# A change to a kernel

A Trainium2 kernel in raw Bass. Each change is traced through the code before it is run; then its result is given, and at the end why.

## The inputs

From the reference program:

~~~python
D_MODEL = 1024
BATCH = 1
SEQ = 512
DEPTH = 2
DEC_BATCH = 8
DEC_SEQ = 1
PAST_LEN = 2048
PAGE_SIZE = 128
EPS = 1e-5
ROPE_THETA = 10000.0
A_HEADS = 8
A_HEAD_DIM = 64
A_WIDTH = A_HEADS * A_HEAD_DIM
A_BRANCHES = ((128, 1), (512, 4), (2048, 16))
A_BUF = 2048
A_QBLOCK = 128
B_HEADS = 4
B_KEY_DIM = 64
B_VAL_DIM = 128
B_QK_WIDTH = B_HEADS * B_KEY_DIM
B_V_WIDTH = B_HEADS * B_VAL_DIM
B_GATE_RANK = 16
B_GATE_TAU = 16.0
B_CHUNK = 64
L0_SPLITS = (A_WIDTH, A_WIDTH, A_WIDTH, B_QK_WIDTH, B_QK_WIDTH, B_V_WIDTH, B_GATE_RANK, B_V_WIDTH)
L0_IN = A_WIDTH * 3 + B_QK_WIDTH * 2 + B_V_WIDTH * 2 + B_GATE_RANK
L0_MIX = A_WIDTH + B_V_WIDTH
C_INNER = 2 * D_MODEL
C_HEAD_DIM = 64
C_HEADS = C_INNER // C_HEAD_DIM
C_GROUPS = 8
C_STATE = 128
C_CONV = 4
C_CONV_DIM = C_INNER + 2 * C_GROUPS * C_STATE
C_CHUNK = 128
L1_IN = C_INNER + C_CONV_DIM + C_HEADS
DT_MIN = 1e-3
DT_MAX = 1e-1
D_FF = 4 * D_MODEL
kernel_name = 'dilated_gla_ssd_hybrid_step'
~~~

The reference program's inputs, by name, type and shape:

~~~text
x_prompt: float32 [1, 512, 1024]
x_sample: float32 [8, 1, 1024]
cache_win_k: float32 [1, 8, 2048, 8, 64]
cache_win_v: float32 [1, 8, 2048, 8, 64]
state_gla: float32 [1, 8, 4, 64, 128]
state_conv: float32 [1, 8, 3, 4096]
state_ssm: float32 [1, 8, 32, 64, 128]
norm_mix: float32 [2, 1024]
norm_mlp: float32 [2, 1024]
norm_final: float32 [1024]
w_in_ab: float32 [1, 1024, 3088]
w_gate_b: float32 [1, 16, 256]
b_gate_b: float32 [1, 256]
w_onorm_b: float32 [1, 128]
w_out_ab: float32 [1, 1024, 1024]
w_in_c: float32 [1, 1024, 6176]
conv_w: float32 [1, 4, 4096]
conv_b: float32 [1, 4096]
dt_bias: float32 [1, 32]
a_log: float32 [1, 32]
d_skip: float32 [1, 32]
w_gnorm_c: float32 [1, 2048]
w_out_c: float32 [1, 2048, 1024]
w_up: float32 [2, 1024, 4096]
w_down: float32 [2, 4096, 1024]
~~~

## The kernel

This version passes the check below. Parts that the changes do not touch are left out, as marked.

~~~python
from contextlib import ExitStack
import numpy as np
import concourse.bass as bass
from concourse import mybir
F32 = mybir.dt.float32
U32 = mybir.dt.uint32
ALU = mybir.AluOpType
ACT = mybir.ActivationFunctionType
AX = mybir.AxisListType.X
P = 128
D = 1024
DC = D // P
TP = 512
NB = 8
T = TP + NB
LO, HI = T // 2, T - T // 2
NT = TP // P
EPS = 1e-5
AH, AD = 8, 64
AW = AH * AD
HP = AW // P
WIN = 2048
BRANCHES = ((128, 1), (512, 4), (2048, 16))
NBR = len(BRANCHES)
# ... lines 25 to 30 stand in the diff
CI = 2048
CG, CHD, CN = 8, 64, 128
CJ = 4
# ... lines 34 to 36 left out
SCALE = AD ** -0.5
# ... lines 38 to 44 left out
SLOTS = 4
# ... lines 46 to 56 left out
T_ATT = 0
T_GATE = T_ATT + 3 * HP
T_GLA = T_GATE + 1
# ... lines 60 to 75 left out
READ = {"u2": 1, "u3": 2, "c22": 3, "c12": 4, "c21": 5}
# ... lines 77 to 106 left out
def build(nc, A):
    ctx = ExitStack()
    with ctx:
        sems = {}
        def sem(name):
            if name not in sems:
                sems[name] = ctx.enter_context(nc.semaphore(name))
            return sems[name]
        def sb(name, shape, dt=F32, stack=ctx):
            return stack.enter_context(nc.sbuf_tensor(name, shape, dt))
# ... lines 117 to 119 left out
        B = [ctx.enter_context(nc.psum_tensor(f"bank{i}", [P, 512], F32)) for i in range(8)]
        ring = sb("ring", [P, RING, DC, P])
        h = sb("h", [P, DC, T])
        hn = sb("hn", [P, DC, T])
# ... lines 124 to 137 left out
        rotm = sb("rotm", [P, P], stack=a)
        cos = sb("cos", [P, T], stack=a)
        sin = sb("sin", [P, T], stack=a)
# ... lines 141 to 152 stand in the diff
        samp = sb("samp", [NB, 3, AW], stack=a)
        gath = sb("gath", [P, 2, NBR, AW], stack=a)
        gprod = sb("gprod", [P, NBR, AW], stack=a)
        s3 = sb("s3", [P, NBR, NB * AH], stack=a)
# ... lines 157 to 169 stand in the diff
        rg = sb("rg", [P, BH, T], stack=a)
        b0 = ExitStack()
        qraw = sb("qraw", [P, T], stack=b0)
# ... lines 173 to 183 left out
        gt = sb("gt", [P, 6, T], stack=b1)
        vdiag = sb("vdiag", [NB, 2, NB, P], stack=b1)
        loga = sb("loga", [P, GP, T], stack=b1)
        latok = gprod[:, 0].rearrange("p (t k) -> p t k", k=P)
        bT = gprod[:, 1].rearrange("p (c t) -> p c t", c=NCH)
        decays = sb("decays", [P, 3, GP, NCH, CH], stack=b1)
        eb, enb, ee = (decays[:, i] for i in range(3))
        late_rows = flat(decays[:]).rearrange("p (s i d) -> p s i d", s=2, i=NBR)
# ... lines 192 to 197 stand in the diff
        gsamp = sb("gsamp", [NB, 3, P], stack=b1)
        att = sb("att", [P, 2, NT, P], stack=b1)
        gs0 = sb("gs0", [P, NB, P], stack=b1)
        b1.close()
        a.close()
        m = ExitStack()
        ssum = sb("ssum", [P, WSLOTS, 3, DC // 2, P], stack=m)
        p1c = sb("p1c", [P, LO], stack=m)
# ... lines 206 to 212 stand in the diff
        m.close()
        c = ExitStack()
        pg = sb("pg", [P, 2, 24], stack=c)
# ... lines 216 to 260 left out
        units_multiplied = sem("units_multiplied")
        copied = [sem("pair0_copied"), sem("pair1_copied")]
# ... lines 263 to 267 left out
        hn_ready = sem("hn_ready")
        caches_written = sem("caches_written")
        def lo(n):
            return B[2 * (n % 2)][:, 0:LO]
        def hi(n):
            return B[2 * (n % 2) + 1][:, 0:HI]
# ... lines 274 to 292 left out
        def _(sp):
# ... lines 294 to 297 left out
            for s in range(RING):
                load(s, s)
                if s == 1:
                    for name in FIRST_CONSTS:
                        sp.dma_start(const_tiles[name][:], A["consts"][name]).then_inc(consts_in, 16)
            for name in LATE_CONSTS:
                sp.dma_start(const_tiles[name][:], A["consts"][name]).then_inc(late_consts_in, 16)
# ... lines 305 to 324 left out
            for high, (cols, _) in enumerate(MATMULS):
                for first, end, scaled in ((0, 2, "y_scaled_vector"), (Y_SHARE, DC, "y_scaled_pool"),
# ... lines 327 to 329 left out
                    sp.dma_start(A["y"][:, first:end, cols], hn[:, first:end, cols]).then_inc(sem("y_written"), 16)
# ... lines 331 to 333 left out
        def _(pool):
# ... lines 335 to 345 left out
            def gather(n):
                kind, b = COPIES[n]
                if n >= SLOTS:
                    if n - SLOTS < NB:
                        pool.wait_ge(sem("keys_scored"), n - SLOTS + 1)
                    else:
                        pool.wait_ge(sem("values_mixed"), n - SLOTS + 1 - NB)
                for i, (w, d) in enumerate(BRANCHES):
                    pool.dma_start(slot[n % SLOTS][:, i], A["cache_" + kind][b, WIN - w:WIN:d]).then_inc(
                        sem(f"gathered{n % SLOTS}"), 16)
# ... lines 356 to 359 left out
            for hp in range(HP):
                pool.wait_ge(sem("rope_done"), 2 * hp + 2)
                pool.dma_start(A["pk"][hp], kr[:, 0:TP]).then_inc(sem("k_written"), 16)
                pool.wait_ge(copied[(T_ATT + 3 * hp + 2) % 2], turns_before(T_ATT + 3 * hp + 2) + 1)
# ... lines 364 to 367 left out
            pool.wait_ge(sem("o_copied"), AH)
# ... lines 369 to 371 left out
            for gp in range(GP):
# ... lines 373 to 375 left out
                else:
                    pool.wait_ge(sem("o_copied"), AH)
# ... lines 378 to 425 left out
            for high, (cols, _) in enumerate(MATMULS):
                pool.wait_ge(sem("last_root"), high + 1)
                for k in range(Y_SHARE, DC):
                    nc.gpsimd.tensor_tensor(hn[:, k, cols], hn[:, k, cols], rstd[:, cols], ALU.mult).then_inc(
# ... lines 430 to 435 left out
        def _(pe):
            mm = nc.tensor.matmul
            def unit(w, n, s, count, src, first=0, last=True, start=True, ready=None, blocks=range(DC), used=True,
                     between=None):
                pe.wait_ge(ring_in[s], count * 16)
                for cols, half in MATMULS:
                    for k in blocks:
                        if ready is not None:
                            pe.wait_ge(*ready(k, cols.start > 0))
                        x = mm(half(n), ring[:, s, k], src[:, first + k, cols],
# ... lines 446 to 449 left out
            def bank_free(n, more=0):
                if n >= 2:
                    pe.wait_ge(copied[n % 2], turns_before(n) + more)
            def norm(r, banks=B[4:6]):
                pe.wait_ge(squares_added, (r + 1) * DC)
                for bank, (cols, _) in zip(banks, MATMULS):
                    mm(bank[:, 0:cols.stop - cols.start], ones, rstd[:, cols], start=True, stop=True).then_inc(
# ... lines 457 to 462 left out
            def project():
# ... lines 464 to 471 left out
                unit(w, n, w % RING, w // RING + 1, hn,
                     ready=normed(0) if w == 0 else None)
            def gates():
                n = T_GATE
                bank_free(n)
# ... lines 477 to 483 stand in the diff
                    pe.wait_ge(copied[n % 2], turns_before(n) + 1)
                    if hp and not i:
                        pe.wait_ge(sem("pt_copied"), 2 * hp * len(PT_COPIES))
                    elif hp:
                        pe.wait_ge(sem("o_copied"), 2 * hp)
                    for j, cols in enumerate((slice(0, LO), slice(LO, T))):
                        x = mm(B[4 + 2 * i + j][:, 0:cols.stop - cols.start], rotm[:], raw[:, cols],
                               start=True, stop=True)
                    x.then_inc(sem("rotated"), 1)
            def to_tokens(hp):
                pe.wait_ge(sem("rope_done"), 2 * hp + 2)
                n = T_ATT + 3 * hp + 2
                pe.wait_ge(copied[n % 2], turns_before(n) + 1)
# ... lines 497 to 501 left out
            def scores(hp, e):
# ... lines 503 to 505 left out
                rows = slice(AD * e, AD * e + AD)
                for i, j in enumerate(ORDERS[e]):
# ... lines 508 to 511 left out
                    mm(B[4 + j][:, 0:(j + 1) * P], qr[rows, j * P:(j + 1) * P], kr[rows, 0:(j + 1) * P],
                       start=True, stop=True).then_inc(sem("scored"), 1)
            def mix_values(hp, e):
# ... lines 515 to 523 left out
                for kt in range(NT):
                    pe.wait_ge(sem("pt_copied"), hd * len(PT_COPIES) + min(kt, 2) + 1)
                    mm(B[7][AD * e:AD * e + AD, kt * P:TP], vtok[:, kt, AD * e:AD * e + AD],
                       pt[:, PT_AT[kt]:PT_AT[kt] + TP - kt * P], start=kt == 0, stop=kt == NT - 1,
                       skip_group_check=True).then_inc(sem("pv_done"), 1)
            def sample_q(b):
                if b < 2:
                    pe.wait_ge(sem("pt_copied"), AH * len(PT_COPIES))
# ... lines 532 to 534 left out
                mm(B[4 + b % 2][:, 0:AW], selb[:, b, :], samp[:, 0, :], start=True, stop=True).then_inc(
                    sem("sample_q_spread"), 1)
            def sample_rows():
                pe.wait_ge(sem("keys_scored"), NB)
                for i in range(NBR):
                    pe.transpose(B[6][0:NB * AH, i * P:(i + 1) * P], s3[:, i, :], ident[:])
                for i, bank in enumerate((4, 5, 7)):
                    x = mm(B[bank][0:NB * AH, 0:AW], rep[:], samp[:, i, :], start=True, stop=True)
                x.then_inc(sem("sample_tensor"), 1)
            def sample_cols():
                pe.wait_ge(sem("sample_vector"), 2)
                for i in range(NBR):
# ... lines 547 to 569 stand in the diff
                    pe.wait_ge(copied[T_GATE % 2], turns_before(T_GATE) + 1)
                    pe.wait_ge(sem("pt_copied"), AH * len(PT_COPIES))
                    pe.wait_ge(sem("o_copied"), AH)
                else:
                    pe.wait_ge(sem("gate_folded"), gp)
                for j, cols in enumerate((slice(0, LO), slice(LO, T))):
                    x = mm(B[6 + j][:, 0:cols.stop - cols.start], wgate[:, gp * P:(gp + 1) * P], glow[:, cols],
                           start=True, stop=True)
                x.then_inc(sem("gate_logits"), 1)
            def gate_turn(gp):
                pe.wait_ge(sem("gate_folded"), GP)
                pe.wait_ge(sem("loga_ready"), gp + 1)
                for t in range(NT):
                    x = pe.transpose(B[6][:, t * P:(t + 1) * P], loga[:, gp, t * P:(t + 1) * P], ident[:])
                x.then_inc(sem("loga_turned"), 1)
            def gate_sums(gp):
# ... lines 586 to 588 left out
                for t in range(NT):
                    x = mm(B[7][:, t * P:(t + 1) * P], latok[:, t, :], tri64[:], start=True, stop=True)
                x.then_inc(sem("gates_summed"), 1)
            def gla_tokens(gp):
# ... lines 593 to 598 left out
                for i in range(2):
                    n = T_GLA + 6 * gp + 2 + i
                    pe.wait_ge(copied[n % 2], turns_before(n) + 1)
# ... lines 602 to 608 left out
            def gla_att(gp):
                pe.wait_ge(sem("gla_tokens_ready"), gp + 1)
                for t in range(NT):
                    for e in range(2):
                        rows = slice(BK * e, BK * e + BK)
# ... lines 614 to 616 left out
                for ch in range(NCH):
                    for e in range(2):
                        rows = slice(CH * (ch % 2), CH * (ch % 2) + CH)
# ... lines 620 to 623 left out
            def gla_out(gp):
                pe.wait_ge(sem("gla_masked"), gp + 1)
                pe.wait_ge(sem("gla_chained"), gp + 1)
                for t in range(NT):
# ... lines 628 to 630 left out
                    for ch in (2 * t, 2 * t + 1):
                        for e in range(2):
                            rows = slice(BK * e, BK * e + BK)
                            if ch:
                                x = mm(B[6 + e][:, ch * CH:(ch + 1) * CH], gst[rows, ch, :],
                                       gt[rows, 0, ch * CH:(ch + 1) * CH], start=False, stop=ch % 2 == 1,
                                       skip_group_check=True)
                x.then_inc(sem("gla_out"), 1)
                for bh in range(2):
                    for e in range(2):
                        x = mm(B[4 + bh][BK * e:BK * e + BK, :], gsamp[:, 0, BK * e:BK * e + BK],
                               vdiag[:, e, 4 * bh:4 * bh + 4, :].rearrange("k b v -> k (b v)"), start=True, stop=True,
                               skip_group_check=True)
                x.then_inc(sem("gla_sample_kv"), 1)
            def gla_sample_out(gp):
                pe.wait_ge(sem("gla_stepped"), gp + 1)
                for b in range(NB):
                    for e in range(2):
                        rows = slice(BK * e, BK * e + BK)
                        x = mm(B[4 + e][:, b:b + 1], gs0[rows, b, :], qg[rows, gp, TP + b:TP + b + 1],
                               start=True, stop=True, skip_group_check=True)
                x.then_inc(sem("gla_sample_out"), 1)
            def gla_norm(gp):
                pe.wait_ge(sem("gla_squares"), 2 * gp + 2)
                for e in range(2):
                    for j, cols in enumerate((slice(0, LO), slice(LO, T))):
                        x = mm(B[4 + 2 * e + j][:, 0:cols.stop - cols.start], ones, gt[:, 2 + e, cols],
# ... lines 658 to 676 left out
                if b % 2:
                    project()
            sample_rows()
# ... lines 680 to 689 stand in the diff
            gate_sums(1)
            assert U_OUT0 % RING == 0
            def out_half(j, part):
                n, w = (T_OUT0, T_OUT0B)[part] + j, U_OUT0 + j
                bank_free(n)
                split = HP if j < DC // 2 else HP + 2
                if part == 0 and j == DC // 2:
                    pe.wait_ge(sem("gla_mixed"), 2)
                unit(w, n, w % RING, w // RING + 1, mixT, blocks=range(split) if part == 0 else range(split, DC),
                     used=part == 1)
# ... lines 700 to 739 left out
            def mlp(layer, r, base, t_before):
# ... lines 741 to 745 left out
                def may_start(m, n):
# ... lines 747 to 754 left out
                    if m == 4 and n == layer * QUADS:
                        for t in (t_before - 2, t_before - 1):
                            pe.wait_ge(copied[t % 2], turns_before(t) + 1)
# ... lines 758 to 894 left out
            mm(B[6][:, 2 * NT * CH_ALL:512], ones[0:NB], flat(sad), start=True, stop=True).then_inc(
# ... lines 896 to 946 left out
        def _(act):
            run = nc.scalar.activation
            tally = Tally(act)
            step = sem("act_step")
            for name in NORM_CONSTS:
                act.dma_start(const_tiles[name][:], A["consts"][name]).then_inc(norm_consts_in, 16)
            def squared(k):
                run(hn[:, k], h[:, k], ACT.Square).then_inc(squares, 1)
            def weigh_turns(r, t_written):
                for k in range(DC):
                    act.wait_ge(copied[(t_written + k) % 2], turns_before(t_written + k) + 1)
                    run(hn[:, k], h[:, k], ACT.Copy, scale=norms[:, r, k]).then_inc(hn_ready, 1)
# ... lines 959 to 970 left out
            def copy_turn(n, dst, units=None, scale=1.0):
                if units is not None:
                    act.wait_ge(units_multiplied, units)
                run(dst[:, 0:LO], lo(n), ACT.Copy, scale=scale).then_inc(step, 1)
                run(dst[:, LO:T], hi(n), ACT.Copy, scale=scale).then_inc(copied[n % 2], 1)
                tally.total[id(step)] = tally.total.get(id(step), 0) + 1
# ... lines 977 to 981 left out
            def copy_next():
                w = at[0]
                if w >= U_OUT0:
                    return
                at[0] += 1
                if w < U_GLA:
                    n, hp, i = T_ATT + w, w // 3, w % 3
                    if hp:
                        if i < 2:
                            act.wait_ge(sem("rotated"), 2 * hp)
                            act.wait_ge(sem("rope_done"), 2 * hp)
                        else:
                            act.wait_ge(sem("v_turned"), hp)
                            act.wait_ge(sem("v_written"), 16 * hp)
                    copy_turn(n, (qraw, kraw, vraw)[i], w + 1, SCALE if i == 0 else 1.0)
                    return
# ... lines 998 to 1006 stand in the diff
                else:
                    act.wait_ge(units_multiplied, w + 1)
                    run(rg[:, 2 * gp + i - 4, 0:LO], lo(n), ACT.Tanh, scale=0.5).then_inc(step, 1)
                    tally.total[id(step)] += 1
                    run(rg[:, 2 * gp + i - 4, LO:T], hi(n), ACT.Tanh, scale=0.5).then_inc(sem("r_tanh"), 1)
# ... lines 1012 to 1016 left out
            def pt_copies(hd):
                if hd:
                    act.wait_ge(sem("pv_done"), hd * NT)
                for i, (bank, at, end) in enumerate(PT_COPIES):
                    act.wait_ge(sem("p_turned"), hd * len(PT_COPIES) + i + 1)
                    run(pt[:, at:end], B[bank][:, 0:end - at], ACT.Copy).then_inc(sem("pt_copied"), 1)
            for _ in range(3):
                copy_next()
            for hp in range(HP):
                copy_next()
                exps(2 * hp)
                copy_next()
                pt_copies(2 * hp)
                exps(2 * hp + 1)
                copy_next()
                pt_copies(2 * hp + 1)
            def gate_exp(gp):
                act.wait_ge(sem("gate_folded"), gp + 1)
                run(gt[:, 1, :], gt[:, 1, :], ACT.Exp).then_inc(sem("gate_expd"), 1)
            def gate_tokens(gp):
                act.wait_ge(sem("loga_turned"), gp + 1)
                run(flat(latok), B[6][:], ACT.Copy).then_inc(sem("latok_ready"), 1)
            def gate_decays(gp):
                act.wait_ge(sem("sums_copied"), gp + 1)
                tally.done(run(flat(eb[:, gp]), flat(bT), ACT.Exp), step)
                tally.done(run(flat(enb[:, gp]), flat(bT), ACT.Exp, scale=-1.0), step)
                tally.done(run(sdec[:, gp], loga[:, gp, TP:T], ACT.Exp), step)
# ... lines 1044 to 1046 left out
            for b in range(1, NB, 2):
                copy_next()
            copy_next()
            act.wait_ge(sem("sample_vector"), 1)
            tally.done(run(flat(sexp[:]), B[6][0:NB * AH, 0:NBR * P], ACT.Exp, bias=sst[:, 2:3],
# ... lines 1052 to 1059 stand in the diff
            gate_decays(1)
            def gla(gp):
                act.wait_ge(sem("gla_turned"), gp + 1)
                tally.done(run(flat(ketok), B[6][:], ACT.Copy), step)
                run(flat(gvtok[:, 0]), B[7][:], ACT.Copy).then_inc(sem("gla_tok_act"), 1)
                copy_next()
                copy_next()
                act.wait_ge(sem("gla_sample_kv"), gp + 1)
                for e in range(2):
                    run(gt[:, 4 + e, 0:TP], B[6 + e][:], ACT.Copy).then_inc(sem("gla_o_copied"), 1)
                copy_next()
                act.wait_ge(sem("gla_sample_out"), gp + 1)
                for e in range(2):
                    tally.done(run(gt[:, 4 + e, TP:T], B[4 + e][:, 0:NB], ACT.Copy), step)
                act.wait_ge(sem("gla_o_copied"), 2 * gp + 2)
                for e in range(2):
                    run(gt[:, 2 + e, :], gt[:, 4 + e, :], ACT.Square).then_inc(sem("gla_squares"), 1)
                copy_next()
                act.wait_ge(sem("gla_squares_summed"), gp + 1)
                for e in range(2):
                    tally.done(run(gt[:, 2 + e, 0:LO], B[4 + 2 * e][:, 0:LO], ACT.Sqrt, bias=eps[:, 0:1],
                                   scale=1.0 / BV), step)
                    run(gt[:, 2 + e, LO:T], B[5 + 2 * e][:, 0:HI], ACT.Sqrt, bias=eps[:, 0:1],
# ... lines 1083 to 1085 left out
            def mlp(layer):
# ... lines 1087 to 1094 left out
                for c in range(CHUNKS):
                    for f in range(FQ + DQ):
                        n = layer * QUADS + c * (FQ + DQ) + f
                        act.wait_ge(sem("products"), 6 * n + DONE[1])
                        run(p1c[:], B[4][:, 0:LO], ACT.Copy).then_inc(sem("p1_copied"), 1)
# ... lines 1100 to 1123 left out
            def conv_in(g, j):
# ... lines 1125 to 1130 left out
                run(xe[:, j, 3:3 + LO], lo(n), ACT.Copy).then_inc(cstep, 1)
                run(xe[:, j, 3 + LO:3 + TP], hi(n)[:, 0:TP - LO], ACT.Copy).then_inc(cstep, 1)
                run(xs[:, j, 3, :], hi(n)[:, TP - LO:HI], ACT.Copy).then_inc(copied[n % 2], 1)
# ... lines 1134 to 1141 left out
            def gate(g, d, i):
                n = T_SSD + 4 + i
                act.wait_ge(units_multiplied, g * SSD_UNITS + (U_SSD + 4 + i + 1))
                run(gz[:, d, i, 0:LO], lo(n), ACT.Tanh, scale=0.5).then_inc(cstep, 1)
                run(gz[:, d, i, LO:T], hi(n), ACT.Tanh, scale=0.5).then_inc(sem("z_tanh"), 1)
            def mix(g, d, nxt):
# ... lines 1148 to 1151 left out
                run(flat(btok[:]), B[6][:], ACT.Copy).then_inc(sem("btok_ready"), 1)
                act.wait_ge(sem("ssamp_read"), g + 1)
                act.wait_ge(sem("cums_in"), g * 16 + 16)
                for j in range(CJ):
                    rows = slice(CHD * (j % 2), CHD * (j % 2) + CHD)
                    run(efeat[rows, j // 2, :], flat(seg[:, j])[rows, P:TP], ACT.Exp).then_inc(
# ... lines 1158 to 1212 left out
            run(cumrows, B[4][0:CH_ALL, :], ACT.Copy).then_inc(sem("tab_begun"), 1)
# ... lines 1214 to 1231 left out
        def _(dve):
            V = nc.vector
            tally = Tally(dve)
            step = sem("vec_step")
            do = lambda ins, name=None: tally.done(ins, step if name is None else sem(name))
            def add_square(r, k, late=False):
# ... lines 1238 to 1240 left out
                V.tensor_tensor(rstd[:], rstd[:], hsq[:, k % 2] if late else hn[:, k], ALU.add).then_inc(
                    squares_added, 1)
            def add_and_weigh(r, k):
                add_square(r, k)
                dve.wait_ge(squares_added, k + (r * DC + 1))
                V.tensor_scalar(hn[:, k], h[:, k], norms[:, r, k], None, ALU.mult).then_inc(hn_ready, 1)
# ... lines 1247 to 1249 left out
            def norm(r):
                for cols, _ in MATMULS:
                    root(r, cols)
# ... lines 1253 to 1263 stand in the diff
                do(V.scalar_tensor_tensor(p, p, 1.0, s, ALU.add, ALU.mult))
            do(V.memset(rstd[:], 0.0))
            for k in range(DC):
# ... lines 1267 to 1272 left out
            def next_gate():
# ... lines 1274 to 1282 left out
                V.scalar_tensor_tensor(rg[:, tile, 0:LO], rg[:, tile, 0:LO], 1.0, lo(n), ALU.add,
                                       ALU.mult).then_inc(sem("first_half"), 1)
                V.scalar_tensor_tensor(rg[:, tile, LO:T], rg[:, tile, LO:T], 1.0, hi(n), ALU.add,
                                       ALU.mult).then_inc(copied[n % 2], 1)
# ... lines 1287 to 1319 left out
            def take_out(hp, e):
                dve.wait_ge(sem("pv_done"), (2 * hp + e + 1) * NT)
                rows = slice(AD * e, AD * e + AD)
                do(V.tensor_copy(mixT[rows, hp, 0:TP], B[7][rows, :]), "o_copied")
# ... lines 1324 to 1336 left out
            def fold_gate(gp):
                dve.wait_ge(sem("gate_logits"), gp + 1)
                x, e = gt[:, 0], gt[:, 1]
# ... lines 1340 to 1349 stand in the diff
                dve.wait_ge(sem("gates_summed"), gp + 1)
                if gp:
                    dve.wait_ge(sem("decays_ready"), gp)
# ... lines 1353 to 1356 left out
            for b in range(NB):
                dve.wait_ge(sem("sample_q_spread"), b + 1)
                dve.wait_ge(sem(f"gathered{b % SLOTS}"), 16 * NBR * (b // SLOTS + 1))
                do(V.tensor_tensor(gprod[:], slot[b % SLOTS], B[4 + b % 2][:].unsqueeze(1).to_broadcast((P, NBR, AW)),
                                   ALU.mult))
                do(V.tensor_reduce(s3[:, :, b * AH:(b + 1) * AH],
                                   gprod[:].rearrange("p i (k d) -> p i k d", k=AH), AX, ALU.add), "keys_scored")
                if b == 1:
                    dve.wait_ge(sem("v_written"), 16 * HP)
# ... lines 1366 to 1375 stand in the diff
            do(V.tensor_reduce(sst[:, 0:1], B[6][0:NB * AH, 0:NBR * P], AX, ALU.max))
            do(V.tensor_tensor(sst[:, 0:1], sst[:, 0:1], sst[:, 1:2], ALU.max))
            do(V.tensor_scalar(sst[:, 2:3], sst[:, 0:1], -1.0, None, ALU.mult), "sample_vector")
            do(V.memset(spt, 0.0))
            next_gate()
            dve.wait_ge(sem("sample_expd"), 1)
            do(V.scalar_tensor_tensor(sst[:, 5:6], sst[:, 4:5], float(NBR), sst[:, 3:4], ALU.mult, ALU.add))
            do(V.reciprocal(sst[:, 6:7], sst[:, 5:6]))
            do(V.scalar_tensor_tensor(sst[:, 7:8], sst[:, 4:5], float(NBR), sst[:, 6:7], ALU.mult, ALU.mult))
            do(V.tensor_scalar(sdiag[:], ident[0:NB * AH, 0:NB * AH], sst[:, 7:8], None, ALU.mult))
            do(V.tensor_scalar(flat(sexp[:]), flat(sexp[:]), sst[:, 6:7], None, ALU.mult), "sample_vector")
            dve.wait_ge(sem("sample_tensor"), 2)
            own = spt.rearrange("p i (c r) k -> p (i c) r k", r=NB // 2)
            turned = B[4][:, 0:NBR * NB * AH].rearrange("p (e r k) -> p e r k", r=NB // 2, k=AH)
# ... lines 1390 to 1400 stand in the diff
            def scaled(gp):
                for i in range(2):
                    n = T_GLA + 6 * gp + i
                    dve.wait_ge(copied[n % 2], turns_before(n) + 1)
# ... lines 1405 to 1407 left out
                do(V.tensor_tensor(gt[:, 0, 0:TP], qg[:, gp, 0:TP], flat(eb[:, gp]), ALU.mult))
                do(V.tensor_tensor(gt[:, 1, 0:TP], kg[:, gp, 0:TP], flat(enb[:, gp]), ALU.mult))
# ... lines 1410 to 1442 left out
            def gla_normed(gp, e2):
# ... lines 1444 to 1449 left out
                dve.wait_ge(copied[n % 2], turns_before(n) + 1)
                do(V.scalar_tensor_tensor(mixT[:, HP + hd], gt[:, 4 + e2], 0.5, rg[:, hd], ALU.mult,
                                          ALU.mult), "gla_mixed")
            def residual(n, block_of_h, units, done=units_multiplied):
                dve.wait_ge(done, units)
                V.tensor_tensor(h[:, block_of_h, 0:LO], h[:, block_of_h, 0:LO], lo(n), ALU.add).then_inc(
                    sem("first_half"), 1)
                V.tensor_tensor(h[:, block_of_h, LO:T], h[:, block_of_h, LO:T], hi(n), ALU.add).then_inc(
# ... lines 1458 to 1466 left out
                first = tick(V.tensor_tensor(ssum[:, s, 0], a21, a22, ALU.add), "vec_step")
                tick(V.tensor_tensor(a21, a11, a21, ALU.subtract), "vec_step")
                dve.wait_ge(*first)
                second = tick(V.tensor_tensor(ssum[:, s, 1], ssum[:, s, 0], a11, ALU.subtract), "vec_step")
# ... lines 1471 to 1602 left out
            ins = V.tensor_tensor(dtmp[0:NB, 0, NT], bank[0:NB, NT * CH_ALL:(NT + 1) * CH_ALL], dtb[0:NB], ALU.add)
            ins.then_inc(copied[T_DT % 2], 1)
            dve.wait_ge(copied[T_DT % 2], turns_before(T_DT) + 1)
# ... lines 1606 to 1612 stand in the diff
                                      nega[:].unsqueeze(1).to_broadcast((P, NT + 1, CH_ALL)), ALU.mult, ALU.mult))
            do(V.tensor_tensor(sad, dts[0:NB, 1, NT].unsqueeze(1).to_broadcast((NB, NB, CH_ALL)),
                               deltac[:].unsqueeze(2).to_broadcast((NB, NB, CH_ALL)), ALU.mult), "dt_folded")
# ... lines 1616 to 1626 left out
            def taps(g, d, j):
                n = T_SSD + j
                dve.wait_ge(copied[n % 2], g * (SSD_UNITS // 2) + (turns_before(n) + 1))
# ... lines 1630 to 1653 left out
            def gate(g, d, i):
# ... lines 1655 to 1658 left out
                V.scalar_tensor_tensor(gz[:, d, i, LO:T], gz[:, d, i, LO:T], 1.0, hi(n), ALU.add,
                                       ALU.mult).then_inc(copied[n % 2], 1)
# ... lines 1661 to 1675 left out
            def mix(g, d, nxt, prev):
# ... lines 1677 to 1696 left out
                def step_states(half):
                    if half == 0:
                        dve.wait_ge(sem("sx_in"), g * 16 + 16)
                    dve.wait_ge(sem("ssm_decayed"), g * 2 + (half + 1))
# ... lines 1701 to 1762 left out
                dve.wait_ge(copied[n % 2], g * (SSD_UNITS // 2) + (turns_before(n) + 1))
# ... lines 1764 to 1815 left out
            for cols, _ in MATMULS:
                root(4, cols)
                for k in range(Y_SHARE):
                    V.tensor_tensor(hn[:, k, cols], hn[:, k, cols], rstd[:, cols], ALU.mult).then_inc(
                        sem("y_scaled_vector"), 1)
def _constants():
    k = np.arange(P)
    out = {}
    out["ident"] = np.eye(P)
    out["tri"] = k[:, None] <= k[None, :]
    half = AD // 2
    rot = np.zeros((P, P))
    for m in range(P):
        rot[m + half if m % AD < half else m - half, m] = -1.0 if m % AD < half else 1.0
    out["rotm"] = rot
    pos = np.concatenate([np.arange(TP), np.full(NB, WIN)]).astype(np.float32)
    freq = np.float32(10000.0) ** (-np.arange(half, dtype=np.float32) / np.float32(half))
    ang = (pos[None, :] * freq[k % half][:, None]).astype(np.float32)
    out["cos"], out["sin"] = np.cos(ang), np.sin(ang)
    dist = k[:, None] - np.arange(TP)[None, :] + (TP - P)
    count = sum(((dist >= 0) & (dist <= w) & (dist % d == 0)).astype(int) for w, d in BRANCHES)
    out["lncount"] = np.where(count > 0, np.log(np.maximum(count, 1)), NEVER)
# ... lines 1838 to 1845 stand in the diff
    out = {n: np.ascontiguousarray(v, dtype=np.float32) for n, v in out.items()}
    out["mask64"] = np.ascontiguousarray(same.astype(np.uint32))
    return out
def _unit(w):
    return w.reshape(DC, P, P).transpose(1, 0, 2).reshape(P, DC * P)
def _columns(v):
    return v.reshape(-1, P).T
def kernel(**inputs):
    import concourse.bacc as bacc
    from concourse.bass_utils import run_bass_kernel_spmd
    x = {k: np.asarray(v) for k, v in inputs.items()}
    w_in, w_c = x["w_in_ab"][0], x["w_in_c"][0]
    q_b, g_low = 3 * AW, 3 * AW + 2 * BH * BK + BH * BV
    k_b, v_b, r_b = q_b + BH * BK, q_b + 2 * BH * BK, g_low + RANK
    starts = [i * AW + hp * P for hp in range(HP) for i in range(3)]
    for gp in range(GP):
        starts += [q_b + gp * P, k_b + gp * P, v_b + 2 * gp * P, v_b + (2 * gp + 1) * P,
                   r_b + 2 * gp * P, r_b + (2 * gp + 1) * P]
    units = [_unit(w_in[:, s:s + P]) for s in starts]
# ... lines 1865 to 1881 left out
    arrays = {"units": np.stack(units)}
    assert len(units) == N_UNITS
    tokens = np.concatenate([x["x_prompt"][0], x["x_sample"][:, 0]])
    arrays["xT"] = tokens.T.reshape(DC, P, T).transpose(1, 0, 2)
    consts = _constants()
# ... lines 1887 to 1894 stand in the diff
    consts["dtb"] = np.broadcast_to(x["dt_bias"][0], (P, CH_ALL))
    consts["nega"] = np.broadcast_to(x["a_log"][0], (P, CH_ALL))
    def grouped(v):
        xs, bs, cs = v[..., :CI], v[..., CI:CI + CG * CN], v[..., CI + CG * CN:]
        blocks = np.concatenate([xs.reshape(*v.shape[:-1], CG, 2, P), bs.reshape(*v.shape[:-1], CG, 1, P),
                                 cs.reshape(*v.shape[:-1], CG, 1, P)], axis=-2)
        return np.moveaxis(blocks, (-1, -3, -2), (0, 1, 2))
    two = lambda v: v.reshape(CG, 2, P).transpose(2, 0, 1)
    consts["parm"] = np.concatenate([
        grouped(x["conv_w"][0]).reshape(P, CG, 4 * TAPS), grouped(x["conv_b"][0]),
        two(np.repeat(x["d_skip"][0], CHD)), two(x["w_gnorm_c"][0]),
        grouped(x["state_conv"][0].transpose(1, 0, 2)).reshape(P, CG, 4 * 3 * NB)], axis=2)
    arrays.update({"const_" + n: v for n, v in consts.items()})
    arrays["cache_k"] = x["cache_win_k"][0].reshape(NB, WIN, AW)
    arrays["cache_v"] = x["cache_win_v"][0].reshape(NB, WIN, AW)
    arrays["gla0"] = x["state_gla"][0].reshape(NB, GP, P, BV).transpose(1, 2, 0, 3)
    arrays["ssm0"] = x["state_ssm"][0].reshape(NB, CG, CJ * CHD, CN).transpose(1, 3, 0, 2).reshape(CG, CN, NB * GW)
    outs = {"y": (P, DC, T), "pk": (HP, P, TP), "pv": (HP, P, TP), "win_k": (NB, WIN, AW), "win_v": (NB, WIN, AW),
# ... lines 1913 to 1916 left out
    arrays = {n: np.ascontiguousarray(v) for n, v in arrays.items()}
# ... lines 1918 to 1921 left out
    aps["consts"] = {n: aps["const_" + n] for n in consts}
    build(nc, aps)
    r = run_bass_kernel_spmd(nc, [arrays], core_ids=[0]).results[0]
    got = {n: np.asarray(r["out_" + n]) for n in outs}
# ... lines 1926 to 1942 left out
~~~

## The check

Each version is built for the chip and then run in the instruction-level simulator with its race detector on. The run must end, and the outputs must be finite and agree with the reference within bounds. A version can fail by a data race, a semaphore race, a deadlock, NaN or inf, wrong values, a read of memory that it has not written, or a refusal by the build. The simulator fills memory that was never written with NaN and refuses most reads of bytes that still belong to an earlier tile.

## Change 1, to the kernel above

~~~diff
--- before.py
+++ after.py
@@ -25,6 +25,7 @@
 BH, BK, BV = 4, 64, 128
 GP = BH // 2
 RANK, TAU, CH = 16, 16.0, 64
+QR = P // 4
 NCH = TP // CH
 FF = 4096
 FC = FF // P
@@ -141,12 +142,12 @@
         lncount = sb("lncount", [P, TP], stack=a)
         selb = sb("selb", [NB, NB, P], stack=a)
         rep = sb("rep", [NB, NB * AH], stack=a)
-        ownhead = sb("ownhead", [NB * AH, AW], stack=a)
+        ownhead = sb("ownhead", [P, AW], stack=a)
         delta = sb("delta", [NB, NB], stack=a)
         tri64 = sb("tri64", [P, P], stack=a)
         mask64 = sb("mask64", [P, P], U32, stack=a)
-        wglow = sb("wglow", [P, DC, RANK], stack=a)
-        wgate = sb("wgate", [RANK, BH * BK], stack=a)
+        wglow = sb("wglow", [P, DC, QR], stack=a)
+        wgate = sb("wgate", [P, BH * BK], stack=a)
         bgate = sb("bgate", [P, GP], stack=a)
         wonorm = sb("wonorm", [P, 1], stack=a)
         mixT = sb("mixT", [P, DC, T], stack=a)
@@ -157,13 +158,12 @@
         krep = gprod[0:NB * AH, 0]
         kscr = gprod[0:NB * AH, 1]
         vrep = gprod[0:NB * AH, 2]
-        own_mix = gprod[0:NB * AH, 0]
         spt = flat(gprod[:])[:, 0:NBR * NB * NB * AH // 2].rearrange("p (i b k) -> p i b k", i=NBR, b=NB)
         sexp = sb("sexp", [NB * AH, NBR, P], stack=a)
         sst = sb("sst", [NB * AH, 10], stack=a)
         sdiag = sb("sdiag", [NB * AH, NB * AH], stack=a)
-        foldb = sb("foldb", [NB * AH, NB], stack=a)
-        glow = sb("glow", [RANK, T], stack=a)
+        foldb = sb("foldb", [P, NB // 2], stack=a)
+        glow = sb("glow", [P, T], stack=a)
         qg = sb("qg", [P, GP, T], stack=a)
         kg = sb("kg", [P, GP, T], stack=a)
         vg = sb("vg", [P, BH, T], stack=a)
@@ -192,6 +192,7 @@
         slot = [gath[:, 0], gath[:, 1], late_rows[:, 0], late_rows[:, 1]]
         sdec = sb("sdec", [P, GP, NB], stack=b1)
         rows_left = flat(gath[:])
+        own_mix = rows_left[:, 0:2 * AW].rearrange("p (i d) -> p i d", i=2)
         gst = rows_left[:, 0:(NCH + 1) * P].rearrange("p (c v) -> p c v", v=P)
         ketok = rows_left[:, (NCH + 1) * P:(NCH + 1) * P + TP].rearrange("p (t k) -> p t k", k=P)
         gvtok = rows_left[:, (NCH + 1) * P + TP:(NCH + 1) * P + 3 * TP].rearrange("p (e t v) -> p e t v", e=2, v=P)
@@ -206,7 +207,7 @@
         u2 = sb("u2", [P, LO], stack=m)
         u3 = sb("u3", [P, LO], stack=m)
         cq = sb("cq", [P, 4, LO], stack=m)
-        mpad = sb("mpad", [P, P + 16], stack=m)
+        mpad = sb("mpad", [P, 2 * P + 16], stack=m)
         hnt = sb("hnt", [P, DC // 2, 4, LO], stack=m)
         hid = sb("hid", [P, FQ, 7, LO], stack=m)
         hsq = sb("hsq", [P, 2, T], stack=m)
@@ -477,7 +478,9 @@
                 pe.wait_ge(late_consts_in, 16 * len(LATE_CONSTS))
                 for cols, half in MATMULS:
                     for k in range(DC):
-                        x = mm(half(n)[0:RANK], wglow[:, k], hn[:, k, cols], start=k == 0, stop=k == DC - 1)
+                        rows = slice(k % 4 * QR, k % 4 * QR + QR)
+                        x = mm(half(n)[rows], wglow[:, k], hn[:, k, cols], start=k < 4, stop=k >= DC - 4,
+                               skip_group_check=True)
                 x.then_inc(sem("glow_summed"), 1)
             def rotate(hp):
                 for i, (raw, n) in enumerate(((qraw, T_ATT + 3 * hp), (kraw, T_ATT + 3 * hp + 1))):
@@ -547,23 +550,27 @@
                     x = pe.transpose(B[4][:, i * NB * AH:(i + 1) * NB * AH], sexp[:, i, :],
                                      ident[0:NB * AH, 0:NB * AH])
                 x.then_inc(sem("sample_tensor"), 1)
-            def sample_mix():
-                pe.wait_ge(sem("sample_vector"), 3)
+            def sample_mix(part):
                 half = NB * AH // 2
-                mm(B[5][0:NB * AH, :], sdiag[:], vrep, start=True, stop=False, skip_group_check=True)
-                for b in range(NB):
+                if part == 0:
+                    pe.wait_ge(sem("sample_vector"), 3)
+                    for i in range(2):
+                        mm(B[4 + i][NBR * half:P, :], sdiag[:, half * i:half * i + half], vrep, start=True, stop=True,
+                           skip_group_check=True)
+                for b in range(part * NB // 2, (part + 1) * NB // 2):
                     n = NB + b
-                    rows = slice(half * (b // (NB // 2)), half * (b // (NB // 2)) + half)
                     pe.wait_ge(sem(f"gathered{n % SLOTS}"), 16 * NBR * (n // SLOTS + 1))
                     for i in range(NBR):
-                        x = mm(B[5][rows, :], spt[:, i, b, :], slot[n % SLOTS][:, i], start=False,
-                               stop=b % (NB // 2) == NB // 2 - 1 and i == NBR - 1, skip_group_check=True)
+                        x = mm(B[4 + part][half * i:half * i + half, :], spt[:, i, b, :], slot[n % SLOTS][:, i],
+                               start=b % (NB // 2) == 0, stop=b % (NB // 2) == NB // 2 - 1, skip_group_check=True)
                     x.then_inc(sem("values_mixed"), 1)
             def sample_fold():
                 pe.wait_ge(sem("sample_vector"), 4)
+                half = NB // 2
                 for hp in range(HP):
-                    x = mm(B[4][:, hp * NB:(hp + 1) * NB], own_mix[:, hp * P:(hp + 1) * P], foldb[:],
-                           start=True, stop=True)
+                    for i in range(2):
+                        x = mm(B[4][:, hp * NB + half * i:hp * NB + half * i + half],
+                               own_mix[:, i, hp * P:(hp + 1) * P], foldb[:], start=True, stop=True)
                 x.then_inc(sem("sample_tensor"), 1)
             def gate_logits(gp):
                 if gp == 0:
@@ -680,10 +687,11 @@
             project()
             sample_cols()
             gate_logits(1)
-            sample_mix()
+            sample_mix(0)
             project()
+            sample_mix(1)
+            gate_turn(0)
             sample_fold()
-            gate_turn(0)
             gate_sums(0)
             gate_turn(1)
             project()
@@ -998,9 +1006,9 @@
                 n, gp, i = T_GLA + w - U_GLA, (w - U_GLA) // 6, (w - U_GLA) % 6
                 if w == U_GLA:
                     act.wait_ge(sem("glow_summed"), 1)
-                    run(glow[:, 0:LO], lo(T_GATE)[0:RANK], ACT.Copy).then_inc(step, 1)
+                    run(glow[:, 0:LO], lo(T_GATE), ACT.Copy).then_inc(step, 1)
                     tally.total[id(step)] += 1
-                    run(glow[:, LO:T], hi(T_GATE)[0:RANK], ACT.Copy).then_inc(copied[T_GATE % 2], 1)
+                    run(glow[:, LO:T], hi(T_GATE), ACT.Copy).then_inc(copied[T_GATE % 2], 1)
                 if i < 4:
                     copy_turn(n, (qg[:, gp], kg[:, gp], vg[:, 2 * gp], vg[:, 2 * gp + 1])[i], w + 1,
                               BK ** -0.5 if i == 0 else 1.0)
@@ -1052,8 +1060,8 @@
                            accum_out=sst[:, 3:4]), step)
             run(sst[:, 4:5], sst[:, 1:2], ACT.Exp, bias=sst[:, 2:3]).then_inc(sem("sample_expd"), 1)
             gate_exp(1)
+            copy_next()
             gate_tokens(0)
-            copy_next()
             gate_decays(0)
             gate_tokens(1)
             copy_next()
@@ -1253,11 +1261,12 @@
                     for k in range(DC):
                         V.scalar_tensor_tensor(hn[:, k, cols], h[:, k, cols], norms[:, r, k], rstd[:, cols],
                                                ALU.mult, ALU.mult).then_inc(hn_ready, 1)
-            def log1p_tail(e, s, s2, p, den):
+            def log1p_start(e, s, s2, den):
                 do(V.tensor_scalar(den, e, 2.0, None, ALU.add))
                 do(V.reciprocal(den, den))
                 do(V.tensor_tensor(s, e, den, ALU.mult))
                 do(V.tensor_tensor(s2, s, s, ALU.mult))
+            def log1p_end(s, s2, p):
                 do(V.tensor_scalar(p, s2, LOG1P[0], None, ALU.mult))
                 for coefficient in LOG1P[1:]:
                     do(V.scalar_tensor_tensor(p, p, coefficient, s2, ALU.add, ALU.mult))
@@ -1340,10 +1349,13 @@
                 do(V.tensor_scalar(x[:, 0:LO], B[6][:, 0:LO], bgate[:, gp:gp + 1], None, ALU.add))
                 do(V.tensor_scalar(x[:, LO:T], B[7][:, 0:HI], bgate[:, gp:gp + 1], None, ALU.add))
                 do(V.scalar_tensor_tensor(e, x, -1.0, x, ALU.mult, ALU.min), "gate_folded")
-            def log_gate(gp):
+            def log_gate_start(gp):
                 x, e, s, s2, p, t = (gt[:, i] for i in range(6))
                 dve.wait_ge(sem("gate_expd"), gp + 1)
-                log1p_tail(e, s, s2, p, t)
+                log1p_start(e, s, s2, t)
+            def log_gate_end(gp):
+                x, e, s, s2, p, t = (gt[:, i] for i in range(6))
+                log1p_end(s, s2, p)
                 do(V.tensor_scalar(x, x, 0.0, 1.0 / TAU, ALU.min, ALU.mult))
                 do(V.scalar_tensor_tensor(loga[:, gp], p, -2.0 / TAU, x, ALU.mult, ALU.add), "loga_ready")
             def gate_decays(gp):
@@ -1366,10 +1378,13 @@
                     dve.wait_ge(sem("k_written"), 16 * HP)
                     do(V.memset(att[:], 0.0))
                     fold_gate(0)
+                if b == 3:
+                    log_gate_start(0)
                 if b in (2, 4, 6, 7):
                     next_gate()
+            log_gate_end(0)
             dve.wait_ge(sem("sample_tensor"), 1)
-            do(V.tensor_tensor(krep, B[5][0:NB * AH, :], ownhead[:], ALU.mult))
+            do(V.tensor_tensor(krep, B[5][0:NB * AH, :], ownhead[0:NB * AH], ALU.mult))
             do(V.tensor_copy(vrep, B[7][0:NB * AH, :]))
             do(V.tensor_tensor_reduce(kscr, B[4][0:NB * AH, :], krep, 1.0, 0.0, ALU.mult, ALU.add,
                                       sst[:, 1:2]))
@@ -1390,11 +1405,12 @@
             for r in range(NB // 2):
                 do(V.tensor_copy(own[:, :, r, AH * r:AH * r + AH], turned[:, :, r]),
                    "sample_vector" if r == NB // 2 - 1 else None)
-            log_gate(0)
             fold_gate(1)
-            log_gate(1)
-            dve.wait_ge(sem("values_mixed"), NB)
-            do(V.tensor_tensor(own_mix, B[5][0:NB * AH, :], ownhead[:], ALU.mult), "sample_vector")
+            log_gate_start(1)
+            log_gate_end(1)
+            for i in range(2):
+                dve.wait_ge(sem("values_mixed"), NB)
+                do(V.tensor_tensor(own_mix[:, i], B[4 + i][:], ownhead[:], ALU.mult), "sample_vector" if i else None)
             dve.wait_ge(sem("sample_tensor"), 3)
             do(V.tensor_copy(mixT[:, 0:HP, TP:T], B[4][:, 0:HP * NB].rearrange("p (a b) -> p a b", a=HP)),
                "sample_out")
@@ -1606,7 +1622,8 @@
             f = lambda i: flat(dtmp[:, i])
             do(V.scalar_tensor_tensor(f(1), f(0), -1.0, f(0), ALU.mult, ALU.min), "dt_folded")
             dve.wait_ge(sem("dt_expd"), 1)
-            log1p_tail(f(2), f(4), f(5), f(6), f(3))
+            log1p_start(f(2), f(4), f(5), f(3))
+            log1p_end(f(4), f(5), f(6))
             do(V.tensor_scalar(f(0), f(0), 0.0, None, ALU.max))
             do(V.scalar_tensor_tensor(flat(dts[:, 0]), f(6), 2.0, f(0), ALU.mult, ALU.add))
             do(V.scalar_tensor_tensor(dts[:, 1], dts[:, 0], -1.0,
@@ -1838,8 +1855,8 @@
     b = np.arange(NB)
     out["selb"] = np.broadcast_to((b[:, None] == b[None, :])[:, :, None], (NB, NB, P))
     out["rep"] = b[:, None] == np.arange(NB * AH)[None, :] // AH
-    out["foldb"] = out["rep"].T
-    out["ownhead"] = np.arange(NB * AH)[:, None] % AH == np.arange(AW)[None, :] // AD
+    out["foldb"] = k[:, None] % (P // 4) // AH == np.arange(NB // 2)[None, :]
+    out["ownhead"] = k[:, None] % AH == np.arange(AW)[None, :] // AD
     out["delta"] = out["deltac"] = np.eye(NB)
     same = (k[:, None] // CH == k[None, :] // CH) & (k[:, None] <= k[None, :])
     out["tri64"] = same
@@ -1887,8 +1904,11 @@
     norms = [_columns(v) for v in (x["norm_mix"][0], x["norm_mlp"][0], x["norm_mix"][1], x["norm_mlp"][1],
                                    x["norm_final"])]
     consts["normc"] = np.concatenate([np.ones((P, P), np.float32), *norms, np.full((P, 1), EPS, np.float32)], axis=1)
-    consts["wglow"] = w_in[:, g_low:g_low + RANK].reshape(DC, P, RANK).transpose(1, 0, 2)
-    consts["wgate"] = x["w_gate_b"][0]
+    consts["wglow"] = np.zeros((P, DC, QR), np.float32)
+    consts["wglow"][:, :, 0:RANK] = w_in[:, g_low:g_low + RANK].reshape(DC, P, RANK).transpose(1, 0, 2)
+    consts["wgate"] = np.zeros((4, QR, BH * BK), np.float32)
+    consts["wgate"][:, 0:RANK] = x["w_gate_b"][0]
+    consts["wgate"] = consts["wgate"].reshape(P, BH * BK)
     consts["bgate"] = _columns(x["b_gate_b"][0])
     consts["wonorm"] = x["w_onorm_b"][0][:, None]
     consts["wdt"] = w_c[:, CI + 2 * CI:].reshape(DC, P, CH_ALL).transpose(1, 0, 2)
~~~

### Trace

1. Hunks in order.
- `QR = P // 4` = 32.
- `ownhead`, `wgate`, `foldb` and `glow` take 128 partitions. `wglow` is 32 wide, and `foldb` goes from 8 to 4 columns.
- `own_mix` leaves `gprod[0:64, 0]` for `rows_left[:, 0:1024]`, and `mpad` grows by 128 floats.
- `gates` accumulates per quadrant. `sample_mix` is split over B[4] and B[5], and `sample_fold` makes two matmuls per `hp`.
- PE order: `sample_mix(0)`, project, `sample_mix(1)`, `gate_turn(0)`, `sample_fold`.
- ACT copies all 128 rows of `glow`, and one `copy_next` moves ahead of `gate_tokens(0)`.
- DVE: `log1p_tail` and `log_gate` are split, the first half of gate 0 moves to b == 3, and `own_mix` is written in two halves.
- Host constants `foldb`, `ownhead`, `wglow` and `wgate` change.

2. Gate low rank. Does interleaving four groups in one bank lose sums? `rows = slice(k % 4 * QR, ...)`: k = 0..3 start quadrants 0..3, and k = 4..7 add to the same quadrants and stop. The Trainium skill's PSUM page says that a starting matmul clears bits over the bank times the quadrants it writes, so k = 1 starting quadrant 1 leaves quadrant 0 alone. Each `wglow[:, k]` gives M = 32, so all 128 rows are written before ACT copies them.

3. Values of the gate. Rows 16..31 of each quadrant come from zero columns of `wglow`, hence are finite zeros. `wgate` is zeros(4, 32, 256) with rows 0..15 filled by broadcast, then reshaped to (128, 256). The K = 128 product sums four partial `glow` blocks against the same weights, which equals the old product. The tile shapes [P, 8, 32] and [P, 256] match the arrays.

4. Sample mix, indices. half = 32. Part 0 first writes B[4][96:128] and B[5][96:128] from `sdiag[:, 32i:32i+32]` and `vrep` (K = 64, N = 512). Then b = 0..3 writes B[4] rows 32i..32i+31 for i = 0..2, starting at b = 0 and stopping at b = 3. Part 1 does b = 4..7 in B[5], starting at b = 4. Does the start at b = 4 wipe the `sdiag` result? Rows 0..95 are quadrants 0..2, while that result sits in quadrant 3, so no. Output starts 0, 32, 64 and 96 are legal column tiles.

5. Bank reuse. B[4] held `turned`, which DVE copies into `spt`; B[5] was read for `krep`. Part 0 waits `sample_vector` >= 3, raised by the r == 3 copy, and the VectorE queue is strict FIFO with each op going through `do`. B[4] is therefore read out before the overwrite. Project uses banks 0..3 through `lo`/`hi`, so nothing between the parts touches B[4] or B[5].

6. Fold. Partition p of B[4+i] stands for sample 4i + (p % 32)//8 and head p % 8. `ownhead` uses k % 8. `foldb` uses k % 32 // 8 against 0..3. `sdiag` column 32i + j lands on row 96 + j, which matches. The four quadrants (three branches and the own token) are summed by K = 128, and the output columns hp*8 + 4i + r are in sample order. The values agree with the old fold.

7. `own_mix` placement. `rows_left[:, 0:1024]` is branches 0 and 1 of slot 0. The last tenant is n = 12, read by PE at b = 4. DVE writes after `dve.wait_ge(sem("values_mixed"), NB)`, that is 8, which follows b = 7 on PE. No gather beyond n = 15 exists. The DMA of n = 12 had landed, because PE waited on `gathered0`. All of [128, 512] in both banks is written before DVE reads it.

8. Does `gst` (columns 0..1151) overwrite `own_mix` before the fold reads it? Its writer is in lines left out. `sample_fold` precedes the GLA matmuls on PE, and DVE waits `sample_tensor` 3 before its later GLA work, so a chained write fed by those products comes after. An early clear by another engine cannot be excluded from the printed lines.

9. Why may `gate_turn(0)` precede the fold? `latok` = `gprod[:, 0]` formerly shared bytes with `own_mix`, and no longer does. It still shares them with `spt` (768 columns from 0). ACT writes `latok` after `loga_turned` 1, issued on PE after `sample_mix(1)`. Matmuls complete in program order on TensorE, so every `spt` read is over. `bT` = `gprod[:, 1]` also overlaps `spt`, but is tied to `gates_summed`, which is later still.

10. B[6] in `gate_turn(0)`: `pe.wait_ge(sem("gate_folded"), GP)` covers both folds' reads. `loga_ready` 1 now arrives early, from `log_gate_end(0)`. B[7] for `gate_sums` is likewise read out by fold 1.

11. Deadlock search.
- PE at `sample_mix(1)` needs gathers 12..15. Pool needs `values_mixed` 1..4, all raised in part 0. Closed.
- PE at `gate_turn(0)` needs DVE `fold_gate(1)`, which needs `gate_logits(1)`, earlier on PE.
- DVE `log_gate_start(1)` needs `gate_exp(1)`, which ACT runs before the moved `copy_next`; that one needs the project between the two parts.
- `sample_fold` needs `sample_vector` 4: DVE gets there through `values_mixed` 8, with no ACT work beyond `gate_exp(1)`.
- ACT `gate_tokens(0)`, then `gate_decays(0)`, depend on PE items that follow in the same order. No cycle.

12. b == 3: `log_gate_start(0)` waits `gate_expd` 1. The hunk's line positions leave `gate_exp(0)` only in the lines hidden before the loop of ACT copies, and its input `gate_folded` 1 is raised at b == 1. DVE does not need itself later.

13. Are gt[:, 2..5] free at b == 3? `gt` reuses b0 bytes. DVE had all `pv_done` counts through `take_out`, and at b == 1 it waited for `v_written` 64 and `k_written` 64, so attention reads and stores are over. Between the halves only `gprod`, `s3` and `rg` are written in the printed lines; `x`, `s` and `s2` survive until `log_gate_end(0)`, which precedes `fold_gate(1)`.

14. Semaphore counts. `sample_vector` still goes 1, 2, 3, 4, with only i = 1 of the last pair counting. `sample_tensor` goes 1, 2, 3 and `values_mixed` reaches 8. The layer 1 call maps den to f(3), s to f(4), s2 to f(5) and p to f(6), as the old argument order did.

15. Space. `wglow` adds 512 bytes ahead of `mixT`, and `mpad` adds 512 bytes ahead of `hnt`, so these two move together. `foldb` shrinks. The total cannot be formed from the printed lines, but the growth is small. In `krep`, `ownhead[0:64]` still starts at partition 0.

16. No fault was found. The riskiest new access is `own_mix` over slot 0, closed on the gather side by `dve.wait_ge(sem("values_mixed"), NB)`; the hidden `gst` writer leaves some doubt. Next is `latok` over `spt`, closed by `gate_turn(0)` standing after `sample_mix(1)`. The forecast is a pass.

Verdict before the run: it passes the check (chance of passing: 82 in 100).

### Result

The version passed the check. It also gave the right result on a Trainium2 chip.

## Why change 1 passed

A near version failed with a data race:

~~~text
RaceCondition: Single-core race (core 0)
WRITE(hnt) without proper synchronization with prior op READ(mixT) which is PE instruction #943, but this WRITE is only synchronized with PE instructions through #935.
Prior Instruction I-1898 :  PE Matmult out=[dt.float32@bank1_set:[[512, 128], [1, 260]]] in=[dt.float32@mixT_set+3900:[[4160, 128], [1, 260]], dt.float32@ring_set+3968:[[8192, 128], [1, 128]]] start_tensor_calc=False stop_tensor_calc=True tile_size=(128, 128) tile_position=(0, 0)  update:S[units_multiplied]++1
[cut]
~~~

From that version to this one:

~~~diff
--- before.py
+++ after.py
@@ -208,5 +208,5 @@
         u3 = sb("u3", [P, LO], stack=m)
         cq = sb("cq", [P, 4, LO], stack=m)
-        mpad = sb("mpad", [P, P + 16], stack=m)
+        mpad = sb("mpad", [P, 2 * P + 16], stack=m)
         hnt = sb("hnt", [P, DC // 2, 4, LO], stack=m)
         hid = sb("hid", [P, FQ, 7, LO], stack=m)
~~~

The easiest place to break is none of the new reads but the placement of `hnt`. Stack `m` is opened after `a.close()`, so its tiles reuse bytes of stack `a`. In the change `wglow` goes from 8 * 16 to 8 * 32 floats per partition, which moves `mixT`, allocated after it, up by 128 floats (512 bytes). Nothing printed in stack `m` ahead of `hnt` grows except `mpad`, by the same 128 floats, so `hnt` keeps its offset to `mixT`: `mpad = sb("mpad", [P, 2 * P + 16], stack=m)`.

The near version differs in that line alone, and its message names the pair. The read `mixT_set+3900` over 260 columns is the last 260 of `mixT`'s 8 * 520 = 4160 floats, taken by PE instruction #943. The write to `hnt` was ordered only through #935. Likely those 128 floats brought `mixT`'s tail under a part of `hnt` written before the last `mixT` matmul is waited for; the exact addresses rest on left-out sizes. The deciding rule comes from the message: a write over reused bytes must be ordered after the last read of them. The kernel before the change had both tiles 512 bytes lower, so the same relation protected it.

The trace in hindsight. Step 15 comes nearest the cause: "`wglow` adds 512 bytes ahead of `mixT`, and `mpad` adds 512 bytes ahead of `hnt`, so these two move together" is right by recount, but it is treated as a space check and never asks which waits depend on that offset. Step 16 names `own_mix` over slot 0 as the riskiest access, while the near run shows `hnt` over `mixT` to be the fragile one. Step 8's doubt over the hidden writer of `gst` is settled for the simulator by its pass; the chip gave the right result in its own run. Steps 8, 11 and 12 leaned partly on left-out lines.

To carry over. When a tile in a stack that is later reused changes size, recompute how far each following tile moves against the tiles that will reuse its bytes, since existing waits may cover only the old overlap; a grown pad can be what keeps the offset.
